# A change to a kernel

A Trainium2 kernel in raw Bass. Each change is traced through the code before it is run; then its result is given, and at the end why.

## The inputs

From the reference program:

~~~python
D_MODEL = 1024
BATCH = 1
SEQ = 256
DEPTH = 1
CTX_LEN = 256
GRID_W = 64
POOL_WINDOWS = (2, 4, 8, 16)
POOL_GROUPS = len(POOL_WINDOWS)
POOL_GROUP_DIM = 128
POOL_WIDTH = POOL_GROUPS * POOL_GROUP_DIM
GLA_HEADS = 4
GLA_DK = D_MODEL // 2
GLA_DV = D_MODEL
GLA_HK = GLA_DK // GLA_HEADS
GLA_HV = GLA_DV // GLA_HEADS
GLA_GATE_RANK = 16
GLA_GATE_NORMALIZER = 16.0
GLA_CHUNK = 64
N_BRANCHES = 2
IN_WIDTHS = (POOL_WIDTH, GLA_DK, GLA_DK, GLA_DV, GLA_DV, N_BRANCHES * D_MODEL, 2 * GLA_GATE_RANK)
IN_SPLITS = tuple(int(s) for s in np.cumsum(IN_WIDTHS)[:-1])
D_IN = int(sum(IN_WIDTHS))
N_GROUPS = 4
EXPERTS_PER_GROUP = 8
N_EXPERTS = N_GROUPS * EXPERTS_PER_GROUP
TOP_K_IN_GROUP = 2
D_EXPERT = D_MODEL // 2
MOD_CHUNKS = 6
EPS = 1e-6
DEPTH_2 = 2
CHUNK = 64
RMS_EPS = 1e-6
DN_WIDTH = D_MODEL // 2
DN_DHEAD = 128
DN_HEADS = DN_WIDTH // DN_DHEAD
DN_CONV = 4
SA_WIDTH = D_MODEL // 4
SA_DHEAD = 64
SA_HEADS = SA_WIDTH // SA_DHEAD
SA_DKV = SA_DHEAD
IDX_HEADS = 4
def setup_inputs(seed=0):
    out = dict(first_inputs(seed))
    for name, value in second_inputs(seed + 1).items():
        if name != "x":
            out[name + "_2"] = value
    return out
def setup_inputs(seed=0):
    import zlib
    import numpy as np
    out = dict(_drawn_inputs(seed))
    spreads = {}
    factors = {'router_grp_b': 8.0,
     'router_exp_b': 4.342,
     'hg_lb_2': 8.0,
     'hg_norm_2': 10.397,
     'gla_onorm_g': 2.914,
     'dn_norm_2': 5.892,
     'g_ffn_post_2': 3.044}
    for name, (base, spread) in spreads.items():
        noise = np.random.default_rng([zlib.crc32(name.encode()), seed]).standard_normal(out[name].shape)
        drawn = base * np.exp(spread * noise) if base else spread * noise
        out[name] = jnp.asarray(drawn.astype(out[name].dtype))
    for name, factor in factors.items():
        out[name] = (out[name] * factor).astype(out[name].dtype)
    return out
~~~

## The kernel

This version passes the check below. Parts that the changes do not touch are left out, as marked.

~~~python
from contextlib import ExitStack
import numpy as np
import concourse.bass as bass
from concourse import mybir
ALU = mybir.AluOpType
ACT = mybir.ActivationFunctionType
F32 = mybir.dt.float32
I32 = mybir.dt.int32
AX = mybir.AxisListType
P = 128
D = 1024
T = 256
KT = D // P
TT = T // P
# ... lines 15 to 24 left out
GH = 4
GDK = 512
# ... lines 27 to 45 left out
FFT = D_FF // P
FFN_CONV = 3
LAYERS = 2
# ... lines 49 to 51 left out
SLAB = 4096
# ... lines 53 to 105 left out
    offs, arrs, at = {}, [], 0
# ... lines 107 to 116 left out
NA = sum(n for _, n in ROWS_A)
# ... lines 118 to 122 left out
    at = 0
# ... lines 124 to 128 left out
def build(nc, W, out):
    offs, _ = constants()
    ctx = ExitStack()
    with ctx:
# ... lines 133 to 135 left out
        def sem(name):
            if name not in sems:
                sems[name] = ctx.enter_context(nc.semaphore(name))
            return sems[name]
        cst = sb("cst", [P, sum(n for _, n in offs.values())])
        def C(name):
            a, n = offs[name]
            return cst[:, a:a + n]
        ring = sb("ring", [P, 6, SLAB])
        colsA = sb("colsA", [P, NA])
# ... lines 146 to 148 left out
        mods = sb("mods", [P, 48, 2])
        ada = sb("ada", [P, 8, KT])
        small = sb("small", [P, 64])
        ARENA = 22100
        arena = sb("arena", [P, ARENA])
        xT = sb("xT", [P, KT, T])
# ... lines 155 to 167 left out
        ringflat = ring[:, :, :].rearrange("p s n -> p (s n)")
        PS = ctx.enter_context(nc.psum_tensor("PS", [P, 8, 512], F32))
        def colA(name, j=0, n=1):
            a = row_at(ROWS_A, name) + j
            return colsA[:, a:a + n]
        params_in = sem("params_in")
        x_in = sem("x_in")
        first_in = sem("first_params_in")
        router_in = sem("router_weights_in")
        consts_in = sem("consts_in")
        wl = [sem(f"slab_in{i}") for i in range(3)]
        wm = [sem(f"mod_slab_in{i}") for i in range(4)]
        vectors_in = sem("vectors_in")
        ml = [sem(f"expert_in{i}") for i in range(6)]
        w1_read, w3_read, y_full = sem("w1_read"), sem("w3_read"), sem("y_full")
        ll = [sem(f"layer_slab_in{i}") for i in range(3)]
        out_done = sem("out_done")
        psum_full = sem("psum_full")
        psum_free = [sem(f"psum_free{b}") for b in range(8)]
        bank_uses = [0] * 8
        units_done = [0]
        def S(name):
            return sem(name)
        class Phase:
            def __init__(self, banks):
                self.banks, self.at, self.layer = banks, {}, 0
            def bank(self, pe, key):
                b = self.banks[len(self.at) % len(self.banks)]
                if bank_uses[b]:
                    pe.wait_ge(psum_free[b], bank_uses[b])
                bank_uses[b] += 1
                units_done[0] += 1
                self.at[(self.layer, key)] = (units_done[0], b, bank_uses[b])
                return b
# ... lines 202 to 208 left out
            def read(self, eng, key):
                u, b, _ = self.at[(self.layer, key)]
                eng.wait_ge(psum_full, u)
                return b
            def place(self, key):
                return self.at[(self.layer, key)][1]
            def freed(self, eng, key):
                _, b, use = self.at[(self.layer, key)]
                eng.wait_ge(psum_free[b], use)
        ph1, ph2, ph3 = Phase(range(1, 8)), Phase(range(4, 8)), Phase([4, 5, 6, 7, 0, 1, 2, 3])
# ... lines 219 to 236 left out
        hboth = A1.take(KT, 2 * T)
# ... lines 238 to 240 left out
        la_flat = A1.take(2 * GH * 2 * T)
# ... lines 242 to 254 left out
        e1 = X1.take(GH, T)
        e2 = X1.take(GH, T)
        lrT = X1.take(2 * T)
# ... lines 258 to 265 stand in the diff
        Sx = la_flat[:, 0:3072].rearrange("p (i d n v) -> p i d n v", i=2, d=2, n=3)
        scT = e1.rearrange("p h (t c) -> p h t c", t=TT)
# ... lines 268 to 294 left out
        def mod(m, v, k):
            return mods[:, 8 * m + k, v:v + 1]
# ... lines 297 to 328 left out
        key, place_of, by_place = (M3.take(N_EXP) for _ in range(3))
# ... lines 330 to 435 left out
        at = 0
# ... lines 437 to 468 left out
        wmod, win = W["w_mod"][0], W["w_in"][0]
        SL1 = [("k", 0, cols(win, K0)), ("v", 0, cols(win, V0)), ("v", 1, cols(win, V0 + 512)),
# ... lines 471 to 473 left out
        SL1 += [("pbr", 0, W["w_pool_br"][0].rearrange("(k p) n -> p k n", p=P)),
                ("gbr", 0, cols(W["w_gla_br"][0], 0)), ("gbr", 1, cols(W["w_gla_br"][0], 512)),
                ("wo", 0, cols(W["w_o"][0], 0)), ("wo", 1, cols(W["w_o"][0], 512))]
        MOD_SLABS = ((0, 1), (2, 3), (4, 5), (6, 7))
        for n, after in enumerate((("u", 0), ("gate", 0), ("gate", 1), ("gate", 2))):
            ks = MOD_SLABS[n]
            at = [e[0:2] for e in SL1].index(after) + 1
            SL1.insert(at, ("mod", n, wmod[ks[0] * P:(ks[-1] + 1) * P, 4096:6144].rearrange("(k p) n -> p k n", p=P)))
# ... lines 482 to 504 stand in the diff
        def lw(name, L, r0, r1, c0, c1):
            return W[name][L:L + 1, r0:r1, c0:c1].rearrange("a (k p) n -> p (a k) n", p=P)
        SL3 = []
        SL3.append(("b", 0, [("w_in_2", 0, D, BQ0, BV0, 0), ("w_in_2", 0, D, BKI0, BWI0, KI0), ("w_in_2", 0, D, BV0, BQI0, TOK0),
                             ("w_in_2", 0, D, AB0, BQ0, TOK0 + SAD), ("w_in_2", 0, D, BWI0, CQ0, TOK0 + SAD + 8)]))
        for name, a, b_ in (("bi", BQI0, BKI0), ("aq", AQ0, AK0), ("ak", AK0, AV0), ("av", AV0, AZ0),
                            ("cqf", CQ0, CI0), ("cig", CI0, CI0 + 512), ("az", AZ0, AB0)):
            SL3.append((name, 0, [("w_in_2", 0, D, a, b_, 0)]))
# ... lines 513 to 521 left out
        for i, (_, _, parts) in enumerate(SL3):
# ... lines 523 to 526 left out
        def slot(i, k=KT):
            return ring[:, i % 3, :].rearrange("p (k n) -> p k n", k=k)
        block = ctx.enter_context(nc.Block())
        @block.tensor
        def _(pe):
            mm = nc.tensor.matmul
            def tiles(ph, key, parts, K, start=0):
                b = ph.bank(pe, key)
                for place, lhsT, rhs in parts:
                    for k in range(K):
                        last = mm(PS[:, b, place] if not isinstance(place, tuple) else PS[place[0], b, place[1]],
                                  lhsT(k), rhs(k), start=(k == 0), stop=(k == K - 1))
# ... lines 539 to 588 stand in the diff
                    if k not in seen:
                        seen.add(k)
                        for name, n in counts(k):
                            pe.wait_ge(S(name), n)
                    return view(k)
# ... lines 594 to 609 stand in the diff
                nc.tensor.transpose(PS[:, b, l * LCOLS:l * LCOLS + P], rowsB[:, l, :], C("ident"))
                n = NC3 - NC_HEAD
                last = nc.tensor.transpose(PS[:, b, l * LCOLS + P:(l + 1) * LCOLS], rowsC[:, l, :],
                                           C("ident")[0:n, 0:n])
            last.then_inc(psum_full, 1)
# ... lines 615 to 644 left out
            last.then_inc(psum_full, 1)
# ... lines 646 to 652 left out
            for d in range(2):
                banks = [ph1.bank(pe, ("z", d, h)) for h in range(GH)]
                for h, b in enumerate(banks):
                    r_ = slice(32 * h, 32 * h + 32)
                    mm(PS[:, b, :], a2[r_, d, h * P:(h + 1) * P], lrT[r_, :], start=True, stop=True).then_inc(psum_full, 1)
# ... lines 658 to 663 left out
            def by_token(name, src, count):
                for d in range(2):
                    pe.wait_ge(S("keys_decayed"), count + d)
# ... lines 667 to 702 left out
            for h in range(GH):
# ... lines 704 to 730 left out
                last.then_inc(psum_full, 1)
            project("gate", 2, "gate", hx)
            for h in range(GH):
# ... lines 734 to 739 left out
                last.then_inc(psum_full, 1)
# ... lines 741 to 758 left out
            def wo_unit(t, j, between=None):
# ... lines 760 to 766 left out
                last.then_inc(psum_full, 1)
            def h2_sums(b, t):
                for i in range(2):
                    pe.wait_ge(S("h2_parts"), 2 * t + i + 1)
                    last = mm(PS[:, b, 0:P], C("ones"), part2[:, t, i, :], start=(i == 0), stop=(i == 1))
                last.then_inc(psum_full, 1)
            def route(t):
                pe.wait_ge(router_in, 64)
                b = ph2.bank(pe, ("route", t))
                for k in range(KT):
                    pe.wait_ge(S("h2_ready"), KT * t + k + 1)
                    mm(PS[:, b, 0:36], h2T[:, k, th(t)], rw[:, k, :], start=(k == 0), stop=False)
                mm(PS[:, b, 0:36], C("ones")[0:1, :], rb[0:1, :], start=False, stop=True).then_inc(psum_full, 1)
            def h2_turned(t):
                for g in range(2):
                    b = ph2.bank(pe, ("h2t", t, g))
                    for k in range(4):
                        last = nc.tensor.transpose(PS[:, b, k * P:(k + 1) * P], h2T[:, 4 * g + k, th(t)], C("ident"))
                    last.then_inc(psum_full, 1)
# ... lines 786 to 791 left out
            for j in range(2):
                last_unit1[where1[("wo", j)]] = ("wo", 1, j)
# ... lines 794 to 800 stand in the diff
                mm(PS[:, b, :], ytok[:, 0:P], ytok[:, 0:512], start=True, stop=True)
# ... lines 802 to 804 left out
            def add_nothing(banks):
                for z in banks:
                    mm(PS[:, z, :], ytok[:, 0:P], ytok[:, 0:512], start=False, stop=True, skip_group_check=True)
# ... lines 808 to 814 left out
            mm(PS[:, b, 32:64], C("before"), m32[0][:, 1], start=False, stop=True, skip_group_check=True).then_inc(psum_full, 1)
# ... lines 816 to 841 left out
            def visit(i, m, spare, first=False):
# ... lines 843 to 845 left out
                for j in range(2):
                    for e in range(2):
                        if j and e:
                            pe.wait_ge(ml[3], i * 16)
                        elif j and spare:
                            pe.wait_ge(wm[2], i * 8 + SPARE_W3_BASE)
                        elif j:
                            pe.wait_ge(ml[2], i * 8 + 8)
                        elif spare:
                            pe.wait_ge(wm[e], i * 8 + SPARE_BASE[e])
# ... lines 856 to 875 left out
                    last = nc.tensor.transpose(PS[:, 4, f * P:(f + 1) * P], hidt[:, f * P:(f + 1) * P], C("ident"))
# ... lines 877 to 995 left out
            half = lambda i: slice(i * T, (i + 1) * T)
# ... lines 997 to 1012 left out
                    last = nc.tensor.transpose(PS[:, b, i * P:(i + 1) * P], v, C("ident"))
                last.then_inc(psum_full, 1)
            for l in range(LAYERS):
# ... lines 1016 to 1194 left out
                def half_of_cg(i):
                    w, _, c0 = fill[0]
# ... lines 1197 to 1266 left out
                def attended(j, tiles_):
                    w = slab3("out", j)
                    for i in tiles_:
                        for k in (4, 5):
                            mm(PS[:, b_out[j], th(i)], w[:, k, th(i)], cat[:, k, th(0)], start=(i == 0 and k == 4), stop=False,
                               skip_group_check=True)
# ... lines 1273 to 1445 left out
                def out_turned(t, g, b):
                    pe.wait_ge(S("x_new"), due("x_new", 5 + 2 * t + g))
                    for k in range(4):
                        last = nc.tensor.transpose(PS[:, b, th(k)], xT[:, 4 * g + k, th(t)], C("ident"))
                    last.then_inc(psum_full, 1)
# ... lines 1451 to 1465 left out
                count = due("part_sums", 13)
                tail_sums = [lambda n=n, b=bt1, c=count + 2 * n: half_sums(b, n, 1, c) for n in range(2)]
            b_ft = [ph3.hold(pe, ("ft", g)) for g in range(2)]
            def scaled_turned(ks):
                pe.wait_ge(S("f_scaled"), ks[-1] // 2 + 1)
                for k in ks:
                    last = nc.tensor.transpose(PS[:, b_ft[k // 4], th(k % 4)], fT[:, k, th(1)], C("ident"))
                return last
            def token_sums(ks):
                pe.wait_ge(S("sq_f"), due("sq_f", 9 + ks[-1] // 2))
# ... lines 1476 to 1481 left out
            token_sums(range(6, KT)).then_inc(psum_full, 1)
            scaled_turned(range(6, KT)).then_inc(S("f_turned"), 1)
        @block.sync
        def _(sp):
            early = offs["one"][0] + 1
            sp.dma_start(cst[:, 0:early], W["consts"][:, 0:early]).then_inc(consts_in, 16)
            for s, name in enumerate(("ctx", "x")):
                sp.dma_start(xraw[:, s, :, :], W[name][0].rearrange("(t p) d -> p t d", p=P)).then_inc(x_in, 16)
# ... lines 1490 to 1504 stand in the diff
                        for k in range(4, KT):
                            before = [n for n in range(k) if MOD_HOMES[n] == MOD_HOMES[k]][-1]
                            sp.wait_ge(S("mod_rows"), before + 1)
                            mod_slab(1, k)
                    if SL1[i - 3][0] == "v":
                        sp.wait_ge(S("sum_products"), 14 if SL1[i - 3][1] else 4)
                        sp.wait_ge(S("weights_summed"), 4)
                    elif SL1[i - 3][0] == "mod":
                        sp.wait_ge(S("mod_rows"), KT + MOD_SLABS[SL1[i - 3][1]][-1] + 1)
                    else:
                        ph1.read(sp, last_unit1[i - 3])
                sp.dma_start(slot(i, src.shape[1]), src).then_inc(wl[i % 3], 16)
            sp.wait_ge(S("og_ready"), 1)
            ph1.read(sp, ("yp", 1))
            sp.dma_start(rw[:, :, 0:N_GRP], W["router_grp_w"][0].rearrange("(k p) n -> p k n", p=P)).then_inc(router_in, 16)
            sp.dma_start(rw[:, :, N_GRP:], W["router_exp_w"][0].rearrange("(k p) n -> p k n", p=P)).then_inc(router_in, 16)
            sp.dma_start(rb[0:1, 0:N_GRP], W["router_grp_b"]).then_inc(router_in, 16)
            sp.dma_start(rb[0:1, N_GRP:], W["router_exp_b"]).then_inc(router_in, 16)
# ... lines 1523 to 1526 left out
            def fetch(s, src, k):
                sp.dma_start(ring[:, s, :].rearrange("p (k n) -> p k n", k=k), src).then_inc(ml[s], 16)
            def fetch_half(s, src, part, arrived):
                k = src.shape[1] // 2
                sp.dma_start(ring[:, s, part * 2048:(part + 1) * 2048].rearrange("p (k n) -> p k n", k=k),
                             src[:, part * k:(part + 1) * k, :]).then_inc(arrived, 16)
            def fetch_spare(e, src):
                sp.dma_start(spare_w1[e].rearrange("p (k n) -> p k n", k=KT), src).then_inc(wm[e], 16)
# ... lines 1535 to 1541 stand in the diff
            fetch(3, *first[3])
            for i in range(len(SL1) - 3, len(SL1)):
                (ph2 if last_unit1[i][0] == "wo" else ph1).read(sp, last_unit1[i])
                fetch(i % 3, *first[i % 3])
                if i == len(SL1) - 3:
                    sp.wait_ge(S("mixed_ready"), 4)
                    fetch_spare(1, second[1])
            def fetch_spare_w3(src):
                sp.dma_start(spare_w3.rearrange("p (k n) -> p k n", k=KT), src).then_inc(wm[2], 16)
# ... lines 1551 to 1577 left out
            def first_refill(now, following):
                sp.wait_ge(half_read, loaded1[0] + 1)
# ... lines 1580 to 1587 left out
                sp.wait_ge(half_read, loaded1[0] + 2)
# ... lines 1589 to 1628 left out
            for l in range(LAYERS):
                ph3.layer = l
                for i, (name, j, parts) in enumerate(SL3):
# ... lines 1632 to 1649 left out
                    for q, (wn, r0, r1, c0, c1, o) in enumerate(parts):
                        k, n = (r1 - r0) // P, c1 - c0
                        base = q * k * n if len(parts) > 1 else 0
                        dst = (ring[:, i % 3, 0:k * BW].rearrange("p (k n) -> p k n", k=k)[:, :, o:o + n] if name == "b" else
                               ring[:, i % 3, base:base + k * n].rearrange("p (k n) -> p k n", k=k))
                        sp.dma_start(dst, lw(wn, l, r0, r1, c0, c1)).then_inc(ll[i % 3], 16)
# ... lines 1656 to 1662 left out
        def _(act):
# ... lines 1664 to 1666 left out
            def log_exp_table():
                nc.scalar.preload_act_table_set("natural_log_exp_and_others")
            def rsqrt_mean(view, n, src, b=None, after=None):
                ins = A(view, src, ACT.Ln, scale=1.0 / n, bias=C("eps")[0:view.shape[0], :])
                ins.then_inc(psum_free[b], 1)
                after(act)
                return A(view, view, ACT.Exp, scale=-0.5)
            for n, (dst, src) in enumerate(PARAMS[0:N_FIRST]):
                act.dma_start(dst, src).then_inc(vectors_in if n < 2 else first_in, 16)
            act.wait_ge(S("zeroed"), 1)
            b = ph1.read(act, "cT")
# ... lines 1678 to 1701 stand in the diff
                    A(vtok[:, tile + t, j * 512:(j + 1) * 512], PS[:, ph1.place((bank, t)), :], ACT.Copy)\
                        .then_inc(S("held_copied"), 1)
            mod_row(1)
            for t in range(TT):
                act.wait_ge(S("sum_products"), 11 + t)
                b = ph1.place(("vA", t))
                A(vtok[:, 2 + t, 0:512], PS[:, b, :], ACT.Copy).then_inc(psum_free[b], 1)
# ... lines 1709 to 1712 left out
            A(lrT, PS[:, b, :], ACT.Copy).then_inc(psum_free[b], 1)
            b = ph1.read(act, "lr_sum")
            A(lrT, PS[:, b, :], ACT.Copy).then_inc(psum_free[b], 1)
            for d in range(2):
                for h in range(GH):
                    act.wait_ge(S("absz"), d * GH + h + 1)
                    ins = A(cum[:, d, h, :], cum[:, d, h, :], ACT.Exp)
            link(ins)
# ... lines 1721 to 1727 stand in the diff
                  scale=float((GDK // GH) ** -0.5)).then_inc(psum_free[b], 1)
# ... lines 1729 to 1733 left out
            def decays_of(d):
                A(qd[:, d], cum[:, d, :, T:2 * T], ACT.Exp, scale=inv).then_inc(S("qdki_exp"), 1)
                A(ki[:, d], cum[:, d, :, T:2 * T], ACT.Exp, scale=-inv).then_inc(S("qdki_exp"), 1)
# ... lines 1737 to 1739 left out
            for d, e in ((0, e1), (1, e2)):
                act.wait_ge(S("krc_arg"), d + 1)
                A(e, e, ACT.Exp, scale=inv).then_inc(S("key_decays"), 1)
            act.wait_ge(S("decays"), 1)
            A(dec, lastx, ACT.Exp, scale=inv).then_inc(S("dec_ready"), 1)
# ... lines 1745 to 1749 left out
            A(e1, e1, ACT.Exp, scale=inv).then_inc(S("key_decays"), 1)
            act.wait_ge(S("cumb_ready"), 1)
            decays_of(1)
            A(e2, e2, ACT.Exp, scale=inv).then_inc(S("key_decays"), 1)
            for g in range(2):
                b = ph1.read(act, ("u", 0, g))
                A(hboth[:, 2 * g:2 * g + 2, 0:T], PS[:, b, :].rearrange("p (h t) -> p h t", h=2),
                  ACT.Copy).then_inc(psum_free[b], 1)
            for d in range(2):
                for hp in range(2):
                    b = ph1.read(act, ("s0", d, hp))
                    A(s0[:, d, 2 * hp:2 * hp + 2, :], PS[:, b, :].rearrange("p (h v) -> p h v", h=2),
                      ACT.Copy).then_inc(psum_free[b], 1)
# ... lines 1763 to 1766 left out
            for h in range(GH):
# ... lines 1768 to 1771 left out
                A(osq[h], by_tile, ACT.Square).then_inc(psum_free[b], 1)
# ... lines 1773 to 1775 left out
            A(otok_rstd, otok_rstd, ACT.Exp, scale=-0.5).then_inc(S("otok_steps"), 1)
# ... lines 1777 to 1855 left out
            half = lambda i: slice(i * T, (i + 1) * T)
            for l in range(LAYERS):
# ... lines 1858 to 2015 left out
                def first_taps(m, v):
                    for i in range(2):
                        ins = A(gcv[:, m % 2, 2 * v + i, :], upc[:, m % 2, 2 * v + i, :], ACT.Copy,
                                scale=ffn_tap(FFN_CONV - 1, FFT * v + 2 * m + i))
                    ins.then_inc(S("tapped"), 1)
                for j in range(FIRST_SUMMED, FFT // 2 + 2):
# ... lines 2022 to 2025 left out
                    def hold(n, step, at):
                        act.wait_ge(S("sum_products"), products_due(step, j))
                        A(held[:, n, j % 2], two(ph3.place((at, j))), ACT.Copy).then_inc(S("held_copied"), 1)
# ... lines 2029 to 2036 left out
                    if FIRST_SUMMED < j <= FFT // 2:
                        act.wait_ge(S("sum_products"), products_due("four", j - 1))
                        b = ph3.place(("A", j - 1))
                        A(upc[:, (j - 1) % 2, 2:4, th(0)], two(b), ACT.Copy).then_inc(psum_free[b], 1)
# ... lines 2041 to 2048 left out
                A(first_part, PS[:, b, :], ACT.Copy).then_inc(psum_free[b], 1)
# ... lines 2050 to 2055 left out
                for g in range(4):
                    if g == 3 and l + 1 == LAYERS:
                        b = ph3.read(act, ("xo", 0, 1))
                        A(outt[:, 0, 512:1024], PS[:, b, :], ACT.Copy).then_inc(psum_free[b], 1)
# ... lines 2060 to 2067 left out
            link(A(rcol, PS[:, b, 0:1], ACT.Ln, scale=1.0 / D, bias=C("eps")))
            A(rcol, rcol, ACT.Exp, scale=-0.5).then_inc(S("rs_ready"), 1)
        @block.vector
        def _(dve):
            V = nc.vector
# ... lines 2073 to 2101 stand in the diff
                    by = csil[:, k, 0:1] if g == 1 else csil_kept[:, k:k + 1]
                    dve.wait_ge(arrived, count)
                    if k == 0:
                        ins = V.tensor_scalar(mod_acc[g], src, by, None, ALU.mult)
                    else:
# ... lines 2107 to 2122 stand in the diff
                V.tensor_tensor(v_weights[n], a, b, op).then_inc(S("weights_summed"), 1)
            for h in range(GH):
                b = ph1.read(dve, ("k", 0, h))
                V.tensor_copy(kT[:, h, :], PS[:, b, :]).then_inc(psum_free[b], 1)
# ... lines 2127 to 2136 stand in the diff
                    v_weight_sum(2, v_quarter(1, 1), v_quarter(0, 1), ALU.subtract)
# ... lines 2138 to 2156 left out
                    ins.then_inc(psum_free[b] if frees else S("fourth_read"), 1)
            v_token_sum(0, h_quarter(1, 0), h_quarter(1, 1), ALU.add)
# ... lines 2159 to 2165 stand in the diff
            dve.wait_ge(S("tokens_summed"), 2)
            v_token_sum(3, h_quarter(0, 1), v_tokens[1], ALU.subtract)
            mod_rows(1, range(6, KT))
            v_added("vA", 9, 3, 2, 1, False)
            modulate(1)
# ... lines 2171 to 2173 left out
            for d in range(2):
                for h in range(GH):
                    b = ph1.read(dve, ("z", d, h))
                    bias = colA("gla_ab_f" if d == 0 else "gla_ab_b", h)
                    V.tensor_scalar(la[:, d, h, :], PS[:, b, :], bias, 0.0, ALU.add, ALU.min)
                    V.tensor_scalar(cum[:, d, h, :], PS[:, b, :], bias, None, ALU.add).then_inc(psum_free[b], 1)
# ... lines 2180 to 2279 left out
            for g in range(POOL_G):
                half = 1 << g
                lo = max(half, 1)
                a, z = {0: (1, 80), 1: (2, 79), 2: (4, 77), 3: (8, 73)}[g]
                dst = pads[1 + g % 2]
# ... lines 2285 to 2526 left out
            for l in range(LAYERS):
# ... lines 2528 to 2916 left out
                per = 2 if l + 1 < LAYERS else 1
# ... lines 2918 to 2983 left out
                                       xtok[:, 512 * g:512 * (g + 1)], ALU.mult, ALU.add).then_inc(S("out_copied"), 1)
# ... lines 2985 to 2991 stand in the diff
            ph1.freed(pool, "colsA")
            ph1.freed(pool, "colsL")
            pool.wait_ge(S("mixed_ready"), 4)
            gf = colA("final_norm_g", 0, KT)
# ... lines 2996 to 3000 left out
            nc.gpsimd.tensor_copy(g2b, g2e.unsqueeze(2).broadcast_to([P, KT, P])).then_inc(S("g2_ready"), 1)
# ... lines 3002 to 3102 left out
~~~

## The check

Each version is built for the chip and then run in the instruction-level simulator with its race detector on. The run must end, and the outputs must be finite and agree with the reference within bounds. A version can fail by a data race, a semaphore race, a deadlock, NaN or inf, wrong values, a read of memory that it has not written, or a refusal by the build. The simulator fills memory that was never written with NaN and refuses most reads of bytes that still belong to an earlier tile. The race detector takes semaphore waits and drains, with what follows from them, as order. Queue order serves between TensorE's matmuls and transposes, except in the row-tile case below; on another engine it does not order a compute instruction's write after an earlier compute instruction's read, whatever the distance. It also counts as data races, when nothing orders them, two engines on one PSUM bank and 32-partition quadrant, reads included; two matmuls from different row tiles of one tiling mode into one bank and quadrant; and two Pool instructions in which different Q7 cores both read or both write the same 16 partitions, the cores being counted from each operand's start partition. A wait on an engine's compute instruction covers its earlier compute instructions. Most reads of SBUF or PSUM bytes last written under another tensor's name are refused, padding included.

## Change 1, to the kernel above

~~~diff
--- before.py
+++ after.py
@@ -258,8 +258,8 @@
         a2 = X1.take(2, GDK)
         wlr = X1.take(KT, 32)
         xraw = cum_flat.rearrange("p (s t d) -> p s t d", s=2, t=TT)
-        sqb = la_flat.rearrange("p (k t) -> p k t", k=KT)
-        rstd = e1.rearrange("p h t -> p (h t)")[:, 0:2 * T]
+        xn = la_flat.rearrange("p (s t d) -> p s t d", s=2, t=TT)
+        token_rstd = small[:, 52:56]
         mhalves = [v[:, i * 2048:(i + 1) * 2048] for v in (cum_flat, qdki) for i in range(2)]
         mrow = qT.rearrange("p h t -> p (h t)")[:, 0:512]
         csil = e2.rearrange("p h t -> p (h t)")[:, 0:KT * 32].rearrange("p (k c) -> p k c", k=KT)
@@ -482,23 +482,29 @@
         where1 = {(n, j): i for i, (n, j, _) in enumerate(SL1)}
         def mod_rows(g, k):
             return wmod[k * P:(k + 1) * P, 2048 * g:2048 * (g + 1)]
+        FIRST_PIECES = 4
+        first_mod = wmod[:, 0:2048].rearrange("(n k p) (m h c) -> h n p k m c", n=FIRST_PIECES, k=2, m=2, h=2)
+        def first_place(h, n):
+            if h == 0:
+                v, arrived, count = ring[:, 1 + n // 2, (n % 2) * 2048:(n % 2 + 1) * 2048], wl[1 + n // 2], 64
+            else:
+                home = (2, 3, 0, 1)[n]
+                v, arrived, count = mhalves[home], wm[home], 32
+            return v.rearrange("p (k m c) -> p k m c", k=2, m=2), arrived, count
         def mod_place(g, k):
-            if g == 0 and k < 6:
-                return ring[:, k // 2, (k % 2) * 2048:(k % 2 + 1) * 2048], wl[k // 2], 32
-            if g == 0:
-                return mhalves[k - 4], wm[k - 4], 16
             if g == 1:
                 home = MOD_HOMES[k]
-                return mhalves[home], wm[home], 16 * (MOD_HOMES[:k + 1].count(home) + (home >= 2))
+                return mhalves[home], wm[home], 16 * (MOD_HOMES[:k + 1].count(home) + 2)
             n = [k in ks for ks in MOD_SLABS].index(True)
             i, at = where1[("mod", n)], 2048 * MOD_SLABS[n].index(k)
-            return ring[:, i % 3, at:at + 2048], wl[i % 3], 32 + 16 * (i // 3 + 1)
+            return ring[:, i % 3, at:at + 2048], wl[i % 3], before1[i % 3] + 16 * (i // 3 + 1)
         MOD_HOMES = (2, 0, 1, 3, 0, 1, 3, 0)
         mod_acc = [None, mhalves[MOD_HOMES[0]], X1.view[:, 10240:12288]]
         mod_rows_of = [mrow, mrow, mod_acc[2][:, 0:512]]
-        SPARE_BASE = [16 * MOD_HOMES.count(e) for e in range(2)]
-        SPARE_W3_BASE = 16 * (MOD_HOMES.count(2) + 1)
-        loaded1 = [32 + 16 * len(range(i, len(SL1), 3)) for i in range(3)]
+        SPARE_BASE = [16 * (MOD_HOMES.count(e) + 2) for e in range(2)]
+        SPARE_W3_BASE = 16 * (MOD_HOMES.count(2) + 2)
+        before1 = (16, 64, 64)
+        loaded1 = [before1[i] + 16 * len(range(i, len(SL1), 3)) for i in range(3)]
         half_read, late_half, early_half = wl
         LATE_BASE = loaded1[1] + 32 * (T // FEW)
         last_unit1 = {}
@@ -539,50 +545,63 @@
                 last.then_inc(psum_full, 1)
             def slab(name, j, k=KT):
                 i = where1[(name, j)]
-                pe.wait_ge(wl[i % 3], 32 + 16 * (i // 3 + 1))
+                pe.wait_ge(wl[i % 3], before1[i % 3] + 16 * (i // 3 + 1))
                 return slot(i, k)
             pe.wait_ge(consts_in, 16)
             pe.wait_ge(vectors_in, 32)
             b = ph1.bank(pe, "cT")
             nc.tensor.transpose(PS[:, b, 0:16], rowsA[0:16, :], C("ident")[0:16, 0:16]).then_inc(psum_full, 1)
             pe.wait_ge(x_in, 32)
-            for s, name in enumerate(("ctxT", "xT")):
-                for kp in range(KT // 2):
-                    b = ph1.bank(pe, (name, kp))
-                    for k in (0, 1):
-                        for t in range(TT):
-                            last = nc.tensor.transpose(PS[:, b, k * T + t * P:k * T + (t + 1) * P],
-                                                       xraw[:, s, t, (2 * kp + k) * P:(2 * kp + k + 1) * P], C("ident"))
-                    last.then_inc(psum_full, 1)
+            def turned_pair(key, view, kp):
+                b = ph1.bank(pe, (key, kp))
+                for k in (0, 1):
+                    for t in range(TT):
+                        last = nc.tensor.transpose(PS[:, b, k * T + t * P:k * T + (t + 1) * P],
+                                                   view[:, t, (2 * kp + k) * P:(2 * kp + k + 1) * P], C("ident"))
+                last.then_inc(psum_full, 1)
+            for kp in range(KT // 2):
+                turned_pair("xT", xraw[:, 1], kp)
             pe.wait_ge(first_in, 16 * (N_FIRST - 2))
             b = ph1.bank(pe, "colsA")
             nc.tensor.transpose(PS[:, b, 0:NA], rowsA[:, :], C("ident")[0:NA, 0:NA]).then_inc(psum_full, 1)
-            def modulation(ks):
-                for k in ks:
-                    src, arrived, count = mod_place(0, k)
+            def modulation(h, ns):
+                for n in ns:
+                    src, arrived, count = first_place(h, n)
                     pe.wait_ge(arrived, count)
-                    for j in range(4):
-                        last = mm(PS[32 * j:32 * (j + 1), 0, :], csil[:, k, :], src[:, j * 512:(j + 1) * 512],
-                                  start=(k == 0), stop=(k == KT - 1))
+                    for k in range(2):
+                        for j in range(4):
+                            last = mm(PS[32 * j:32 * (j + 1), 0, T * h:T * (h + 1)], csil[:, 2 * n + k, :],
+                                      src[:, k, j // 2, (j % 2) * T:(j % 2 + 1) * T],
+                                      start=(n == 0 and k == 0), stop=(n == FIRST_PIECES - 1 and k == 1),
+                                      skip_group_check=True)
                     last.then_inc(S("mod_read"), 1)
             def modulation_summed(g):
-                pe.wait_ge(S("mod_added"), g)
+                pe.wait_ge(S("mod_added"), g + 1)
                 pe.wait_ge(S("mod_rows"), KT * g)
                 for j in range(4):
                     last = mm(PS[32 * j:32 * (j + 1), 0, :], C("ones")[:, 0:32], mod_acc[g][:, j * 512:(j + 1) * 512],
                               start=True, stop=True)
                 last.then_inc(S("mod_read"), 1)
+            def first_turned(h):
+                pe.wait_ge(S("mod_row"), h + 1)
+                for f in range(2 * h, 2 * h + 2):
+                    last = nc.tensor.transpose(PS[:, 0, f * P:(f + 1) * P], mrow[:, f * P:(f + 1) * P], C("ident"))
+                last.then_inc(S("mod_turned"), 1)
             def modulation_turned(g):
-                pe.wait_ge(S("mod_row"), g + 1)
+                pe.wait_ge(S("mod_row"), g + 2)
                 for f in range(4):
                     last = nc.tensor.transpose(PS[:, 0, f * P:(f + 1) * P], mod_rows_of[g][:, f * P:(f + 1) * P], C("ident"))
                 last.then_inc(S("mod_turned"), 1)
             pe.wait_ge(S("silu_c"), 1)
-            modulation(range(2))
-            pe.wait_ge(S("squares"), 2)
-            tiles(ph1, "ms", [(slice(0, 512), lambda k: C("ones"), lambda k: sqb[:, k, :])], KT)
-            modulation(range(2, KT))
-            modulation_turned(0)
+            modulation(0, range(1))
+            pe.wait_ge(S("normed"), 4)
+            for kp in range(KT // 2):
+                for s, name in enumerate(("ctxT", "xnT")):
+                    turned_pair(name, xn[:, s], kp)
+                if kp == 1:
+                    modulation(0, range(1, 2))
+            modulation(0, range(2, FIRST_PIECES))
+            first_turned(0)
             def when_ready(counts, view):
                 seen = set()
                 def rows(k):
@@ -594,16 +613,35 @@
                 return rows
             def project(name, j, key, rhs, ntile=4, k=KT):
                 w = slab(name, j, k)
-                n = 2 * T if name == "k" else T
-                per = 512 // n
+                n, per = T, 2
                 for g in range(ntile // per):
                     tiles(ph1, (key, j, g), [
                         (slice(i * n, (i + 1) * n), lambda k, f=g * per + i: w[:, k, f * P:(f + 1) * P], rhs)
                         for i in range(per)], k)
                 last_unit1[where1[(name, j)]] = (key, j, ntile // per - 1)
             hx = lambda k: hboth[:, k, T:2 * T]
-            project("k", 0, "k", when_ready(lambda k: (("h1_context", k + 1), ("h1_tokens", k + 1)),
-                                            lambda k: hboth[:, k, :]))
+            k_weights = slot(0)
+            h_rows = when_ready(lambda k: (("h1_context", k + 1), ("h1_tokens", k + 1)), lambda k: hboth[:, k, :])
+            k_banks = [ph1.bank(pe, ("k", 0, h)) for h in range(GH)]
+            def key_rows(h, ks):
+                for k in ks:
+                    last = mm(PS[:, k_banks[h], :], k_weights[:, k, h * P:(h + 1) * P], h_rows(k), start=(k == 0),
+                              stop=(k == KT - 1), skip_group_check=True)
+                return last
+            half = KT // 2
+            pe.wait_ge(wl[0], 16)
+            for h in range(2):
+                key_rows(h, range(half))
+            modulation(1, range(2))
+            key_rows(2, range(half))
+            modulation(1, range(2, FIRST_PIECES))
+            key_rows(3, range(2))
+            first_turned(1)
+            key_rows(3, range(2, half))
+            slab("k", 0)
+            for h in range(GH):
+                key_rows(h, range(half, KT)).then_inc(psum_full, 1)
+            last_unit1[where1[("k", 0)]] = ("k", 0, GH - 1)
             pe.wait_ge(params_in, 16 * (N_PARAM - N_FIRST))
             b = ph1.bank(pe, "colsL")
             for l in range(LAYERS):
@@ -794,7 +832,7 @@
             h2_turned(0)
             h2_sums(ph2.bank(pe, ("ms2", 1)), 1)
             pe.wait_ge(S("zeroed"), 3)
-            pe.wait_ge(S("mod_added"), 3)
+            pe.wait_ge(S("mod_added"), 4)
             for b in range(1, 4):
                 pe.wait_ge(psum_free[b], bank_uses[b])
             for b in range(4):
@@ -1490,15 +1528,28 @@
             def mod_slab(g, k):
                 dst, arrived, _ = mod_place(g, k)
                 sp.dma_start(dst, mod_rows(g, k)).then_inc(arrived, 16)
-            for k in range(KT):
-                mod_slab(0, k)
-            for i, (name, j, src) in enumerate(SL1):
+            def first_mod_piece(h, n):
+                dst, arrived, _ = first_place(h, n)
+                for k in range(2):
+                    sp.dma_start(dst[:, k], first_mod[h, n, :, k]).then_inc(arrived, 16)
+            def key_half(h):
+                ks = slice(KT // 2 * h, KT // 2 * (h + 1))
+                sp.dma_start(slot(0)[:, ks], SL1[0][2][:, ks]).then_inc(wl[0], 16)
+            for n in range(FIRST_PIECES):
+                first_mod_piece(0, n)
+            key_half(0)
+            for n in range(FIRST_PIECES):
+                if n == 2:
+                    ph1.read(sp, ("xT", 3))
+                    sp.wait_ge(S("normed"), 4)
+                first_mod_piece(1, n)
+            key_half(1)
+            for i, (name, j, src) in enumerate(SL1[1:], 1):
                 if i < 3:
-                    sp.wait_ge(S("mod_read"), 2 * i + 2)
+                    sp.wait_ge(S("mod_read"), 2 * i)
                 else:
                     if i == 3:
                         sp.dma_start(cst[:, early:], W["consts"][:, early:]).then_inc(consts_in, 16)
-                        ph1.read(sp, ("xT", 3))
                         sp.wait_ge(S("mod_read"), KT)
                         for k in range(4):
                             mod_slab(1, k)
@@ -1535,7 +1586,7 @@
             first = {s: (src, k) for s, src, k in expert_weights(0)}
             second = {s: src for s, src, k in expert_weights(2)}
             fetch(4, *first[4])
-            sp.wait_ge(S("mod_turned"), 3)
+            sp.wait_ge(S("mod_turned"), 4)
             fetch(5, *first[5])
             fetch_spare(0, second[0])
             ph1.read(sp, ("gbr", 1, 1))
@@ -1678,24 +1729,35 @@
             A(csil[:, :, 0:2], PS[:, b, 0:16].rearrange("p (v k) -> p k v", v=2), ACT.Silu).then_inc(psum_free[b], 1)
             ph1.freed(act, "cT")
             act.sem_inc(S("silu_c"), 1)
+            log_exp_table()
+            act.wait_ge(x_in, 32)
+            A(xn[:, 0, 0, :], xraw[:, 0, 0, :], ACT.Square, accum_out=token_rstd[:, 0:1])
+            A(xn[:, 1, 0, :], xraw[:, 1, 0, :], ACT.Square, accum_out=token_rstd[:, 2:3]).then_inc(S("squares"), 1)
+            act.wait_ge(S("squares"), 2)
+            link(A(token_rstd, token_rstd, ACT.Ln, scale=1.0 / D, bias=C("eps")))
+            A(token_rstd, token_rstd, ACT.Exp, scale=-0.5).then_inc(S("rstd_ready"), 1)
+            act.wait_ge(S("rstd_ready"), 1)
+            for s in range(2):
+                A(xn[:, s, 0, :], xraw[:, s, 0, :], ACT.Copy, scale=token_rstd[:, 2 * s:2 * s + 1]).then_inc(S("normed"), 1)
             for kp in range(4):
                 b = ph1.read(act, ("ctxT", kp))
                 A(hboth[:, 2 * kp:2 * kp + 2, 0:T], PS[:, b, :].rearrange("p (k t) -> p k t", k=2),
                   ACT.Copy).then_inc(psum_free[b], 1)
-            ph1.freed(act, ("ctxT", 3))
-            A(sqb[:, :, 0:T], hboth[:, :, 0:T], ACT.Square).then_inc(S("squares"), 1)
-            log_exp_table()
-            b = ph1.read(act, "ms")
-            rsqrt_mean(rstd, D, PS[:, b, :], b, lambda e: ph1.freed(e, "ms")).then_inc(S("rstd_ready"), 1)
+            def first_row(h):
+                act.wait_ge(S("mod_read"), 4 * h + 4)
+                at = slice(T * h, T * (h + 1))
+                A(mrow[:, at], PS[:, 0, at], ACT.Copy).then_inc(S("mod_row"), 1)
+                act.wait_ge(S("ada_ready"), h + 1)
+                for k in range(4 * h, 4 * h + 4):
+                    if k % 2 == 0:
+                        ph1.freed(act, ("ctxT", k // 2))
+                    A(hboth[:, k, 0:T], hboth[:, k, 0:T], ACT.Identity, bias=mod(0, 1, k),
+                      scale=ada[:, 1, k:k + 1]).then_inc(S("h1_context"), 1)
+            for h in range(2):
+                first_row(h)
             def mod_row(g):
                 act.wait_ge(S("mod_read"), KT + g)
                 A(mod_rows_of[g], PS[:, 0, :], ACT.Copy).then_inc(S("mod_row"), 1)
-            mod_row(0)
-            act.wait_ge(S("ada_ready"), 1)
-            act.wait_ge(S("normed"), 2)
-            for k in range(KT):
-                A(hboth[:, k, 0:T], hboth[:, k, 0:T], ACT.Identity, bias=mod(0, 1, k),
-                  scale=ada[:, 1, k:k + 1]).then_inc(S("h1_context"), 1)
             for n, (bank, at, tile, j) in enumerate((("vA", 1, 0, 0), ("vD", 5, 2, 1), ("vA", 7, 0, 1))):
                 for t in range(TT):
                     act.wait_ge(S("sum_products"), at + t)
@@ -1721,7 +1783,7 @@
             for d in range(2):
                 for h in range(GH):
                     A(cum[:, d, h, :], cum[:, d, h, :], ACT.Ln, bias=C("one")).then_inc(S("lnz"), 1)
-            act.wait_ge(S("mod_turned"), 2)
+            act.wait_ge(S("mod_turned"), 3)
             for g in range(2):
                 b = ph1.read(act, ("q", 0, g))
                 A(qT[:, 2 * g:2 * g + 2, :], PS[:, b, :].rearrange("p (h t) -> p h t", h=2), ACT.Copy,
@@ -2073,29 +2135,57 @@
             link = Chain(dve, "vec_step")
             V.memset(csil, 0.0).then_inc(S("zeroed"), 1)
             V.memset(a2, 0.0).then_inc(S("zeroed"), 1)
-            for kp in range(4):
-                b = ph1.read(dve, ("xT", kp))
-                V.tensor_copy(xT[:, 2 * kp:2 * kp + 2, :], PS[:, b, :].rearrange("p (k t) -> p k t", k=2))\
-                    .then_inc(psum_free[b], 1)
+            dve.wait_ge(x_in, 32)
+            V.scalar_tensor_tensor(xn[:, 0, 1, :], xraw[:, 0, 1, :], 1.0, xraw[:, 0, 1, :], ALU.mult, ALU.mult,
+                                   accum_out=token_rstd[:, 1:2])
+            V.scalar_tensor_tensor(xn[:, 1, 1, :], xraw[:, 1, 1, :], 1.0, xraw[:, 1, 1, :], ALU.mult, ALU.mult,
+                                   accum_out=token_rstd[:, 3:4]).then_inc(S("squares"), 1)
+            def x_copied(kps):
+                for kp in kps:
+                    b = ph1.read(dve, ("xT", kp))
+                    V.tensor_copy(xT[:, 2 * kp:2 * kp + 2, :], PS[:, b, :].rearrange("p (k t) -> p k t", k=2))\
+                        .then_inc(psum_free[b], 1)
+            x_copied(range(1))
+            dve.wait_ge(S("rstd_ready"), 1)
+            for s in range(2):
+                V.tensor_scalar(xn[:, s, 1, :], xraw[:, s, 1, :], token_rstd[:, 2 * s + 1:2 * s + 2], None, ALU.mult)\
+                    .then_inc(S("normed"), 1)
+            x_copied(range(1, 4))
             b = ph1.read(dve, "colsA")
             V.tensor_copy(colsA[:, :], PS[:, b, 0:NA]).then_inc(psum_free[b], 1)
+            for kp in range(4):
+                b = ph1.read(dve, ("xnT", kp))
+                V.tensor_copy(hboth[:, 2 * kp:2 * kp + 2, T:2 * T], PS[:, b, :].rearrange("p (k t) -> p k t", k=2))\
+                    .then_inc(psum_free[b], 1)
             ph1.freed(dve, "colsA")
-            ph1.freed(dve, ("xT", 3))
-            V.tensor_tensor(sqb[:, :, T:2 * T], xT[:, :, :], xT[:, :, :], ALU.mult).then_inc(S("squares"), 1)
-            dve.wait_ge(S("rstd_ready"), 1)
-            V.tensor_tensor(hboth[:, :, T:2 * T], xT[:, :, :],
-                            rstd[:, T:2 * T].unsqueeze(1).broadcast_to([P, KT, T]), ALU.mult).then_inc(S("normed"), 1)
-            V.tensor_tensor(hboth[:, :, 0:T], hboth[:, :, 0:T],
-                            rstd[:, 0:T].unsqueeze(1).broadcast_to([P, KT, T]), ALU.mult).then_inc(S("normed"), 1)
             bm = row_at(ROWS_A, "b_mod")
             def modulate(g):
-                n = 1 if g else 2
-                dve.wait_ge(S("mod_turned"), g + 1)
-                V.tensor_tensor(mods[:, 16 * g:16 * g + 16, 0:n].rearrange("p (j f) v -> p j f v", j=4),
-                                PS[:, 0, :].rearrange("p (f j c) -> p j f c", f=4, j=4)[:, :, :, 0:n],
-                                colsA[:, bm + 16 * g:bm + 16 * g + 16].rearrange("p (j f) -> p j f", j=4).unsqueeze(3)
-                                .broadcast_to([P, 4, 4, n]), ALU.add).then_inc(S("mod_added"), 1)
-            modulate(0)
+                dve.wait_ge(S("mod_turned"), g + 2)
+                V.tensor_tensor(mods[:, 16 * g:16 * g + 16, 0:1].rearrange("p (j f) v -> p j f v", j=4),
+                                PS[:, 0, :].rearrange("p (f j c) -> p j f c", f=4, j=4)[:, :, :, 0:1],
+                                colsA[:, bm + 16 * g:bm + 16 * g + 16].rearrange("p (j f) -> p j f", j=4).unsqueeze(3),
+                                ALU.add).then_inc(S("mod_added"), 1)
+            def first_modulated(h):
+                dve.wait_ge(S("mod_turned"), h + 1)
+                for m in range(2):
+                    at = 8 * m + 4 * h
+                    ins = V.tensor_tensor(mods[:, at:at + 4, 0:2].rearrange("p (j f) v -> p j f v", j=2),
+                                          PS[:, 0, T * h:T * (h + 1)].rearrange("p (f j c) -> p j f c", f=2, j=4)
+                                          [:, 2 * m:2 * m + 2, :, 0:2],
+                                          colsA[:, bm + at:bm + at + 4].rearrange("p (j f) -> p j f", j=2).unsqueeze(3)
+                                          .broadcast_to([P, 2, 2, 2]), ALU.add)
+                ins.then_inc(S("mod_added"), 1)
+                dve.wait_ge(S("mod_added"), h + 1)
+                for v in range(2):
+                    ins = V.scalar_tensor_tensor(ada[:, v, 4 * h:4 * h + 4], mods[:, 8 + 4 * h:12 + 4 * h, v], 1.0,
+                                                 colA("norm1_g", 4 * h, 4), ALU.add, ALU.mult)
+                ins.then_inc(S("ada_ready"), 1)
+                dve.wait_ge(S("ada_ready"), h + 1)
+                for k in range(4 * h, 4 * h + 4):
+                    if k % 2 == 0:
+                        ph1.freed(dve, ("xnT", k // 2))
+                    V.tensor_scalar(hboth[:, k, T:2 * T], hboth[:, k, T:2 * T], ada[:, 0, k:k + 1], mod(0, 0, k), ALU.mult,
+                                    ALU.add).then_inc(S("h1_tokens"), 1)
             def mod_rows(g, ks):
                 for k in ks:
                     src, arrived, count = mod_place(g, k)
@@ -2107,16 +2197,8 @@
                         dve.wait_ge(S("mod_rows"), KT * (g - 1) + k)
                         ins = V.scalar_tensor_tensor(mod_acc[g], src, by, mod_acc[g], ALU.mult, ALU.add)
                     ins.then_inc(S("mod_rows"), 1)
-            dve.wait_ge(S("mod_added"), 1)
-            for v in range(2):
-                ins = V.scalar_tensor_tensor(ada[:, v, :], mods[:, 8:16, v], 1.0, colA("norm1_g", 0, 8), ALU.add, ALU.mult)
-                if v == 0:
-                    link(ins)
-            ins.then_inc(S("ada_ready"), 1)
-            dve.wait_ge(S("ada_ready"), 1)
-            for k in range(KT):
-                V.tensor_scalar(hboth[:, k, T:2 * T], hboth[:, k, T:2 * T], ada[:, 0, k:k + 1], mod(0, 0, k), ALU.mult, ALU.add)\
-                    .then_inc(S("h1_tokens"), 1)
+            for h in range(2):
+                first_modulated(h)
             def v_weight_sum(n, a, b, op):
                 if n % 2:
                     dve.wait_ge(S("weights_summed"), n)
@@ -2127,10 +2209,9 @@
                 if h == 0:
                     dve.wait_ge(S("silu_c"), 1)
                     link(V.tensor_copy(csil_kept, csil[:, :, 0]))
-                    mod_rows(1, range(1))
                 if h == 1:
                     for j in range(2):
-                        dve.wait_ge(wl[1 + j], 32 + 16)
+                        dve.wait_ge(wl[1 + j], before1[1 + j] + 16)
                     v_weight_sum(0, v_quarter(0, 1), v_quarter(0, 0), ALU.subtract)
                     v_weight_sum(1, v_quarter(1, 1), v_weights[0], ALU.subtract)
                 elif h == 2:
@@ -2159,7 +2240,7 @@
             dve.wait_ge(S("tokens_summed"), 1)
             v_token_sum(1, v_tokens[0], h_quarter(0, 0), ALU.subtract)
             v_token_sum(2, h_quarter(0, 0), h_quarter(1, 0), ALU.subtract)
-            mod_rows(1, range(1, 4))
+            mod_rows(1, range(4))
             v_added("vB", 3, 1, 0, 0, True)
             mod_rows(1, range(4, 6))
             dve.wait_ge(S("sum_products"), 6)
@@ -2985,7 +3066,7 @@
         @block.gpsimd
         def _(pool):
             pool.wait_ge(S("zeroed"), 2)
-            pool.wait_ge(wl[where1[("k", 0)]], 32 + 16)
+            pool.wait_ge(wl[where1[("k", 0)]], before1[0] + 16)
             for dst, src in PARAMS[N_FIRST:]:
                 pool.dma_start(dst, src).then_inc(params_in, 16)
             link = Chain(pool, "pool_step")
~~~

### Trace

1. The diff, hunk by hunk.
 - Views: `sqb` and `rstd` go. `xn` covers `la_flat` (4096 words, s2 × t2 × d1024) and `token_rstd` is `small[:,52:56]`.
 - Slabs: `first_mod`, `first_place`, new counts in `mod_place`, `before1 = (16, 64, 64)`, SPARE bases.
 - TensorE: `turned_pair`, a two-half `modulation` in bank 0, `first_turned`, and the "k" product split by `key_rows`.
 - `mod_added` wait 3 becomes 4.
 - SP: 16 piece loads and two `key_half` loads on `wl[0]`. The `mod_turned` wait becomes 4.
 - ScalarE: squares, rstd, `normed`, `first_row`. Its `mod_turned` wait becomes 3.
 - VectorE: squares, scaling, `first_modulated`. `mod_rows(1, range(1))` moves later.
 - Pool: the wait on `wl[0]` keeps the value 32, now in another form.

2. Channel layout. Piece (h, n) has row blocks 2n and 2n+1 and, for each m, columns m*1024+h*512+c. Quadrant j takes m=j//2, c=(j%2)*256 onward. After the transpose, f and p give block 4h+2(j%2)+f of m. `at = 8 * m + 4 * h` with "(j f)" j=2 names that block, so the values match.

3. Bank 0 for h=0: four quadrants, columns 0:256, start at n=0,k=0. `mod_read` reaches 4, ScalarE copies, `mod_row` 1, and `first_turned(0)` overwrites 0:256. VectorE then reads bank 0. Can `modulation(1, range(2))` write the same bank meanwhile? It comes after `key_rows(0, range(half))`, which waits `h1_tokens` ≥ 1. That follows `dve.wait_ge(S("mod_added"), h + 1)`, hence the PSUM read. Closed. The h=1 start clears bits over columns 0:256 too, but that group is finished and read. `modulation_summed(1)` waits `mod_added` 2, after both halves are read. Later counts are 3 for g=1 and 4 at the end, as the new waits say. `mod_row` is 2 then 3 (`g + 2`), and `mod_turned` is 2, 3, 4. All agree.

4. ph1 banks: cT 1, xT 2-5, colsA 6, ctxT0 7, xnT0 1, ctxT1 2, xnT1 3, ctxT2 4, xnT2 5, ctxT3 6, xnT3 7, k 1-4. Could xnT1 in bank 3 block for ever? It needs VectorE's xT1 copy, after `rstd_ready`, which needs only x, "cT" and the squares. `normed` 4 likewise needs no later TensorE work. Units k0-k3 are numbered together and increment `psum_full` in order h=0..3, before colsL. No cycle is found. ScalarE's `first_row(1)` needs `mod_read` 8, reached before TensorE's `first_turned(1)` wait. `key_rows(3, range(2))` asks only `h1_tokens`/`h1_context` 1 and 2. Closed.

5. Squares and scales. Columns 0 and 2 come from ScalarE, 1 and 3 from VectorE. `squares` ≥ 2 covers all four, `link` stands between Ln and Exp, and `rstd_ready` orders the scaled reads. The rewrites of `xn` follow the squares through the same waits. `C("eps")` was loaded before "cT" could be transposed, and ScalarE has read "cT". Whether another early user shares `small[:,52:56]` is in lines left out.

6. `xraw` lives in `cum_flat`, the first two `mhalves`. Homes for h=1 are 2, 3, 0, 1. At n=2 SP waits for `("xT", 3)` and `normed` 4, which cover TensorE's, ScalarE's and VectorE's reads of `xraw`. `la_flat` is rewritten by the z stage only after TensorE's transposes of `xn`. Closed.

7. Counts. `wl[1]` and `wl[2]` receive four loads each, and `first_place` asks 64, the whole total, even for piece 0. `wm[home]` receives two loads and is asked for 32. `mod_slab(1, k)` follows `mod_read` 8, so it cannot help meet that 32; its own count is 32 plus 16 per load. SL1 slot 1 waits `mod_read` 2 and slot 2 waits 4, after their readers. Moving `mod_rows` 0 to `range(4)` still yields every later count at the same place, where rows 1 to 3 already stood.

8. `wl[0]`. SP issues `key_half(0)` with `.then_inc(wl[0], 16)`, then four pieces of h=1, then `key_half(1)` with the same increment. TensorE does `pe.wait_ge(wl[0], 16)` and reads `k_weights[:, 0..3]`, the first half only. Can that 16 be met by other increments?

9. What stands between the two loads on SP is `ph1.read(sp, ("xT", 3))` and `sp.wait_ge(S("normed"), 4)`. Both derive from x, "cT" and the squares. None derives from arrival of `key_half(0)`, and SP never waits on `wl[0]` here. TensorE reaches its wait after `first_turned(0)`, later than `normed` 4, and nothing goes back from it to SP before `key_half(1)`. So both loads can be in flight on one semaphore while the wait for 16 is pending.

10. The Trainium skill's page "DMA: Bandwidth & Descriptors" says a load posts its 16 as separate engine completions. It says two DMAs in flight on one semaphore can pass a wait for the first with increments of the second, and that completion is not first-in-first-out per issuer. Here, for instance, 10 from half 0 and 6 from half 1 make 16 with rows of half 0 still missing. Even with whole increments of 16, either load could meet the wait.

11. Does another wait cover the first half? `modulation(0, ...)` waits `wl[1]` and `wl[2]`, other loads. `slab("k", 0)` waits 32, but only after the products over k=0..3. VectorE's waits come later still, and Pool's gives TensorE nothing before those products. Nothing closes it. Contrast the second `consts_in` load: it is issued after `mod_read` has passed, hence after TensorE's wait for 16. That chain is missing for `wl[0]`.

12. Neighbours: Pool's 32 on `wl[0]` is safe, since the i=3 load follows TensorE's unit that waited for 32. `mod_acc[1]` in home 2 is rewritten after its piece was read, by `mod_read` 8.

13. Weighing. Layout, bank 0, bank order and `xraw` reuse close. The open fault is `pe.wait_ge(wl[0], 16)` with two unordered loads incrementing `wl[0]`. It is foremost an ambiguous semaphore wait, and the unordered reads of the key weights are its consequence. Forecast: a semaphore race, unless the checker takes one SP queue's loads as completing in order.

Verdict before the run: it fails with a semaphore race (chance of passing: 22 in 100).

### Result

The version failed with a semaphore race.

~~~text
SemaphoreRace: PE (I-160) waits for semaphore $105 slab_in0 >= 16, which can be met by SP (I-7125) (incremented it to 16) and also by SP (I-7136) (incremented it to 32): on hardware the wait may pass after either.
~~~

## Trying a fix

Steps 8 to 11 found it: `slab_in0` is `wl[0]`, I-160 is TensorE's `pe.wait_ge(wl[0], 16)`, and I-7125 and I-7136 are `key_half(0)` and `key_half(1)`. The second increment must follow either that wait or the first load's completion; one SP wait supplies the latter.

~~~diff
--- before.py
+++ after.py
@@ -1544,4 +1544,5 @@
                     sp.wait_ge(S("normed"), 4)
                 first_mod_piece(1, n)
+            sp.wait_ge(wl[0], 16)
             key_half(1)
             for i, (name, j, src) in enumerate(SL1[1:], 1):
~~~

When SP passes the new wait, only `key_half(0)` has incremented `wl[0]`, so 16 means the whole first half has landed. The later increment is ordered after those that TensorE counts. The total stays 32, so `before1` and all later counts hold. The load needs nothing that SP still owes, so no cycle arises. What remains is a fault hidden behind this one, such as another user of `small[:, 52:56]` in left-out lines; that lowers the odds somewhat. Chance of passing: 83 in 100.

The patched version passed the check.

The run confirms that SP's wait for `wl[0]` at 16 removes the race; the patched version was not run on a chip. It cures the fault, since the second increment now follows those that TensorE counts. It gives up the overlap of the two `key_half` loads, and SP's later loads wait too. A separate semaphore for one half would avoid that. Both halves of the split remain.

## Why change 1 failed

The rule is in the message and in the Trainium skill's page "DMA: Bandwidth & Descriptors": DMAs in flight on one semaphore can fill each other's count. A chip could read stale key weights; not run there. The kernel before the change loaded "k" whole, and its wait for 48 needed every load issued on `wl[0]` by then.

The trace in hindsight. The forecast was right, by the right cause. Steps 8 and 9 decided it, step 10 supplied the chip's rule and step 11 excluded other covering waits.

Step 3 is false in "`mod_row` is 2 then 3 (`g + 2`)": that wait is 3 for g=1 and 4 for g=2, which the increments still meet.

Step 1 is false in that Pool's wait on `wl[0]` "keeps the value 32": it was `32 + 16`, which is 48, and becomes `before1[0] + 16`, which is 32. Step 12 judges the new value 32, so its conclusion stands.

Step 4 is inexact in that `key_rows(3, range(2))` asks for counts 1 and 2: `h_rows` keeps one `seen` set, and `key_rows(0, range(half))` has already waited for rows 0 to 3, so this call adds no wait. No cycle follows either way.

Step 5 left other users of `small[:,52:56]` open, and took the place of "eps" in the early constants from lines left out. The patched version keeps both, so its pass settles them for the simulator only.

To carry over. When one load is split in two so that its first half can be used early, check whether the second half can be issued before the wait for the first has passed and before the first half is known to have landed; if so, give the halves separate semaphores, or order the second load after that wait or after the first half's completion, as SP's wait does here.
